# A change to a kernel

A Trainium2 kernel in raw Bass. Each change is traced through the code before it is run; then its result is given, and at the end why.

## The inputs

From the reference program:

~~~python
D_MODEL = 1024
BATCH = 1
SEQ = 512
DEPTH = 2
CHUNK = 64
N_MIXERS = 2
EPS = 1e-6
SSD_EXPAND = 2
SSD_D_INNER = SSD_EXPAND * D_MODEL
SSD_HEAD_DIM = 64
SSD_N_HEADS = SSD_D_INNER // SSD_HEAD_DIM
SSD_N_GROUPS = 8
SSD_HEADS_PER_GROUP = SSD_N_HEADS // SSD_N_GROUPS
SSD_D_STATE = 128
SSD_CONV_W = 4
SSD_BC_DIM = SSD_N_GROUPS * SSD_D_STATE
SSD_CONV_DIM = SSD_D_INNER + 2 * SSD_BC_DIM
SSD_IN_DIM = SSD_D_INNER + SSD_CONV_DIM + SSD_N_HEADS
SC_WIDTH = D_MODEL
SC_CONV_W = 3
FFN_HIDDEN = 2816
FFN_CONV_W = 3
N_SSD_LAYERS = (DEPTH + 1) // 2
N_SC_LAYERS = DEPTH // 2
kernel_name = "hybrid_ssd_shortconv_convffn_sandwich"
_drawn_inputs = setup_inputs
def setup_inputs(seed: int = 0) -> dict:
    key = jax.random.key(seed)
    ks = jax.random.split(key, 20)
    f32 = jnp.float32
    nrm = lambda k, shape, s: jax.random.normal(k, shape, f32) * s
    x = jax.random.normal(ks[0], (BATCH, SEQ, D_MODEL), f32)
    gains = lambda k: 1.0 + nrm(k, (DEPTH, D_MODEL), 0.02)
    dt0 = jnp.exp(jax.random.uniform(ks[8], (N_SSD_LAYERS, SSD_N_HEADS), f32,
                                     np.float32(np.log(1e-3)), np.float32(np.log(1e-1))))
    return {
        "x": x,
        "mix_pre_g": gains(ks[1]),
        "mix_post_g": gains(ks[2]),
        "ffn_pre_g": gains(ks[3]),
        "ffn_post_g": gains(ks[4]),
        "ssd_w_in": nrm(ks[5], (N_SSD_LAYERS, D_MODEL, SSD_IN_DIM), D_MODEL ** -0.5),
        "ssd_conv_w": nrm(ks[6], (N_SSD_LAYERS, SSD_CONV_W, SSD_CONV_DIM), SSD_CONV_W ** -0.5),
        "ssd_conv_b": nrm(ks[7], (N_SSD_LAYERS, SSD_CONV_DIM), 0.01),
        "ssd_dt_bias": dt0 + jnp.log(-jnp.expm1(-dt0)),
        "ssd_A_log": jnp.log(jax.random.uniform(ks[9], (N_SSD_LAYERS, SSD_N_HEADS), f32, 1.0, 16.0)),
        "ssd_D": 1.0 + nrm(ks[10], (N_SSD_LAYERS, SSD_N_HEADS), 0.1),
        "ssd_norm_w": 1.0 + nrm(ks[11], (N_SSD_LAYERS, SSD_D_INNER), 0.02),
        "ssd_w_out": nrm(ks[12], (N_SSD_LAYERS, SSD_D_INNER, D_MODEL), SSD_D_INNER ** -0.5),
        "sc_w_in": nrm(ks[13], (N_SC_LAYERS, D_MODEL, 3 * SC_WIDTH), D_MODEL ** -0.5),
        "sc_conv_w": nrm(ks[14], (N_SC_LAYERS, SC_CONV_W, SC_WIDTH), SC_CONV_W ** -0.5),
        "sc_w_out": nrm(ks[15], (N_SC_LAYERS, SC_WIDTH, D_MODEL), SC_WIDTH ** -0.5),
        "ffn_w_up": nrm(ks[16], (DEPTH, D_MODEL, 2 * FFN_HIDDEN), D_MODEL ** -0.5),
        "ffn_conv_w": nrm(ks[17], (DEPTH, FFN_CONV_W, FFN_HIDDEN), FFN_CONV_W ** -0.5),
        "ffn_conv_b": nrm(ks[18], (DEPTH, FFN_HIDDEN), 0.01),
        "ffn_w_down": nrm(ks[19], (DEPTH, FFN_HIDDEN, D_MODEL), FFN_HIDDEN ** -0.5),
    }
def setup_inputs(seed=0):
    import zlib
    import numpy as np
    out = dict(_drawn_inputs(seed))
    spreads = {}
    factors = {'ffn_post_g': 3.155, 'ssd_conv_b': 3.454, 'ffn_conv_b': 6.286}
    for name, (base, spread) in spreads.items():
        noise = np.random.default_rng([zlib.crc32(name.encode()), seed]).standard_normal(out[name].shape)
        drawn = base * np.exp(spread * noise) if base else spread * noise
        out[name] = __import__('jax').numpy.asarray(drawn.astype(out[name].dtype))
    for name, factor in factors.items():
        out[name] = (out[name] * factor).astype(out[name].dtype)
    return out
~~~

## The kernel

This version passes the check below. Parts that the changes do not touch are left out, as marked.

~~~python
from contextlib import ExitStack, contextmanager
import concourse.bass as bass
from concourse import mybir
F32 = mybir.dt.float32
F32R = mybir.dt.float32r
ALU = mybir.AluOpType
ACT = mybir.ActivationFunctionType
P = 128
EPS = 1e-6
KT = 8
class Tally:
    def __init__(self):
        self.start, self.count, self.per, self.i = 0, 0, 0, None
    def now(self):
        n = self.start + self.count
        return n if self.i is None else self.i * self.per + n
    def up(self, n=1):
        self.count += n
        return self.now()
@contextmanager
def turns(engine, first, end, per):
    for t in per:
        t.start, t.count = t.start + t.count - first * per[t], 0
    with engine.Fori(first, end) as i:
        for t, n in per.items():
            t.i, t.per = i, n
        yield i
        for n, t in enumerate(per):
            assert t.count == t.per, (n, t.count, t.per)
    for t in per:
        t.start, t.count, t.i = t.start + end * t.per, 0, None
def build(nc, x, mix_pre_g, mix_post_g, ffn_pre_g, ffn_post_g, ssd_w_in, ssd_conv_w, ssd_conv_b,
          ssd_dt_bias, ssd_A_log, ssd_D, ssd_norm_w, ssd_w_out, sc_w_in, sc_conv_w, sc_w_out,
          ffn_w_up, ffn_conv_w, ffn_conv_b, ffn_w_down, out):
    _, T, D = x.shape
    C = T // P
    DT = D // P
    DEPTH = mix_pre_g.shape[0]
    INNER = ssd_norm_w.shape[1]
    IT = INNER // P
    HEADS = ssd_D.shape[1]
    GROUPS = 8
    HG = HEADS // GROUPS
    XG = IT // GROUPS
    HX = HG // XG
    HD = P // HX
    STATE = P
    SSD_CW = ssd_conv_w.shape[1]
# ... lines 49 to 51 left out
    HIDDEN = ffn_conv_b.shape[1]
    FT = HIDDEN // P
    CW = ffn_conv_w.shape[1]
    DOWN = [KT, KT, FT - 2 * KT]
# ... lines 56 to 86 left out
    ROWS = [max(at + s.shape[0] for at, s in page) for page in PAGES]
# ... lines 88 to 97 left out
    acs_dram = nc.dram_tensor("acs_dram", [HEADS, T], F32, kind="Internal").ap()
    ctx = ExitStack()
    with ctx:
        def sb(name, shape, dt=F32, stack=ctx):
            return stack.enter_context(nc.sbuf_tensor(name, shape, dt))
        def sem(name):
            return ctx.enter_context(nc.semaphore(name))
        bank = [ctx.enter_context(nc.psum_tensor(f"bank{n}", [P, 512], F32)) for n in range(8)]
        xs = sb("xs", [P, DT, T])
        h_hi, h_lo = sb("h_hi", [P, DT, T], F32R), sb("h_lo", [P, DT, T], F32R)
        w_raw = sb("w_raw", [P, 2, KT, P])
        w_hi, w_lo = sb("w_hi", [P, 2, KT, P], F32R), sb("w_lo", [P, 2, KT, P], F32R)
        ident, ones, tri = sb("ident", [P, P]), sb("ones", [P, P]), sb("tri", [P, P])
        par = sb("par", [P, 4, P])
# ... lines 112 to 117 stand in the diff
            pages = sb("pages", [P, 4, P], stack=start)
        with ExitStack() as ssd:
            y_hi, y_lo = sb("y_hi", [P, IT, T], F32R, ssd), sb("y_lo", [P, IT, T], F32R, ssd)
            acs_tok, dt_tok = sb("acs_tok", [P, C, HEADS], stack=ssd), sb("dt_tok", [P, C, HEADS], stack=ssd)
            d_col = sb("d_col", [P, IT], stack=ssd)
            acs_b = sb("acs_b", [P, HG, T], stack=ssd)
            mask = sb("mask", [P, HG, T], stack=ssd)
            feat = sb("feat", [P, 4, T], stack=ssd)
            pad = sb("pad", [P, 2, SSD_CW - 1 + T], stack=ssd)
            cbm = sb("cbm", [P, T], stack=ssd)
# ... lines 128 to 143 left out
        with ExitStack() as rest:
            hid_hi, hid_lo = sb("hid_hi", [P, FT, T], F32R, rest), sb("hid_lo", [P, FT, T], F32R, rest)
            m = sb("m", [P, DT, T], stack=rest)
            cpad = sb("cpad", [P, CW - 1 + T], stack=rest)
            acc, side, gated = (sb(n, [P, T], stack=rest) for n in ("acc", "side", "gated"))
        with ExitStack() as end:
            out_tok = sb("out_tok", [P, C, D], stack=end)
        x_landed = [sem(f"x_landed{c}") for c in range(C)]
        params_landed, small_landed = sem("params_landed"), sem("small_landed")
        raw_landed = [sem("raw_landed0"), sem("raw_landed1")]
        acs_stored, acs_landed, out_stored = sem("acs_stored"), sem("acs_landed"), sem("out_stored")
        w_hi_done, w_lo_done, unit_done = sem("w_hi_done"), sem("w_lo_done"), sem("unit_done")
        consts_done, x_squared, r_tok_root, r_tok_done = (sem(n) for n in ("consts_done", "x_squared", "r_tok_root", "r_tok_done"))
        xn_ready = sem("xn_ready")
# ... lines 158 to 170 stand in the diff
        out_turned, out_ready = sem("out_turned"), sem("out_ready")
        def one(page_col):
            return par[:, page_col[0], bass.ds(page_col[1], 1)]
        block = ctx.enter_context(nc.Block())
        @block.sync
        def _(sp):
            lo = Tally()
            def load(src, kt=KT, slot=0, free=True):
                n = lo.up()
                if free:
                    sp.wait_ge(w_lo_done, n - 2)
                sp.dma_start(w_raw[:, slot, 0:kt, :], src).then_inc(raw_landed[slot], 16)
            for c in range(C):
                sp.dma_start(x_tok[:, c, :], x[0, c * P:(c + 1) * P, :]).then_inc(x_landed[c], 16)
# ... lines 185 to 231 left out
        def _(pool):
# ... lines 233 to 242 left out
            norms = 0
# ... lines 244 to 255 left out
        def _(act):
            hi, lands, units = Tally(), [Tally(), Tally()], Tally()
            sq, conv, silu, acc_n, gate_n = Tally(), Tally(), Tally(), Tally(), Tally()
            xd, mm_norm, side = Tally(), Tally(), Tally()
            def split(kt=KT):
                slot = hi.count % 2
                n = hi.up()
                act.wait_ge(raw_landed[slot], 16 * lands[slot].up())
                if units.i is not None or units.now() > 0:
                    act.wait_ge(unit_done, units.now())
                nc.scalar.activation(w_hi[:, slot, 0:kt, :], w_raw[:, slot, 0:kt, :], ACT.Copy).then_inc(w_hi_done, 1)
            def unit_ends(kt=KT):
                units.up()
                if kt:
                    split(kt)
                else:
                    act.wait_ge(unit_done, units.now())
            SPLITS = {hi: 1, units: 1, lands[0]: 0.5, lands[1]: 0.5}
            def per(n, **more):
                return {t: int(k * n) for t, k in SPLITS.items()}
# ... lines 276 to 284 stand in the diff
            act.wait_ge(consts_done, 1)
            act.wait_ge(x_squared, C)
            nc.scalar.activation(r_tok[:], sum_sq[:], ACT.Sqrt, bias=eps[:], scale=1.0 / D).then_inc(r_tok_root, 1)
            act.wait_ge(pages_turned, 1)
            for n in range(4):
                last = nc.scalar.copy(par[:, n, 0:ROWS[n]], bank[6][:, n * P:n * P + ROWS[n]])
            last.then_inc(par_done, 1)
# ... lines 292 to 294 left out
            for k in range(DT):
                act.wait_ge(xn_done, k + 1)
                nc.scalar.activation(h_hi[:, k, :], bank[2 + k % 4][:], ACT.Copy, scale=one(col_gain(MIX_PRE, 0, k))).then_inc(h_hi_done, 1)
            split()
            split()
            act.wait_ge(dt_vec, 1)
            nc.scalar.activation(dt_e[:], dt_u[:], ACT.Abs).then_inc(dt_act, 1)
            act.wait_ge(dt_act, 1)
            nc.scalar.activation(dt_e[:], dt_e[:], ACT.Exp, scale=-1.0).then_inc(dt_act, 1)
# ... lines 304 to 316 stand in the diff
                if slot is not None:
                    act.wait_ge(conv_step, conv.now())
                u = mm_of(f)
                nc.scalar.copy(pad[:, f % 2, SSD_CW - 1:], u)
                nc.scalar.activation(feat[:, f, :], u, ACT.Identity, bias=one(col_ssd_b(page_tile)),
                                     scale=one(col_ssd_w(SSD_CW - 1, page_tile))).then_inc(evicted, 1)
# ... lines 323 to 327 left out
            seg, bt, st, ymm, yst = Tally(), Tally(), Tally(), Tally(), Tally()
            exps = Tally()
            exps.up()
            with turns(act, 0, GROUPS, per(6) | {conv: 12, seg: 1, bt: 2, st: 2, yst: 10, sq: 2, exps: EXPS}) as g:
# ... lines 332 to 334 left out
                for j in range(XG):
                    for h in range(HX):
                        rows = slice(h * HD, (h + 1) * HD)
# ... lines 338 to 351 left out
                for j in range(XG):
                    unit_ends()
                    nc.scalar.activation(z_act[:, j, :], bank[j % 2][:], ACT.Silu).then_inc(evicted, 1)
                act.wait_ge(states_mm, st.up())
                nc.scalar.copy(prev[:, 0, :], bank[6][:, 0:HG * HD]).then_inc(prev0_done, 1)
                st.up()
                for j in range(XG):
                    act.wait_ge(y_step, yst.up(4))
                    nc.scalar.activation(y_hi[:, bass.ds(g * XG + j, 1), :], feat[:, 2 + j, :], ACT.Copy,
                                         scale=one(col_norm_w(g * XG + j))).then_inc(y_hi_done, 1)
                    square_of(feat[:, 2 + j, :])
                    yst.up()
            md = Tally()
            def out_proj(o, first):
                for j in range(2):
# ... lines 367 to 373 stand in the diff
            out_proj(0, True)
# ... lines 375 to 381 stand in the diff
                    act.wait_ge(summed, sq.up())
                    nc.scalar.activation(h_hi[:, bass.ds(k, 1), :], xs[:, bass.ds(k, 1), :], ACT.Copy,
                                         scale=one(col_gain(which, layer, k))).then_inc(h_hi_done, 1)
                    nc.scalar.activation(square[:], xs[:, bass.ds(k, 1), :], ACT.Square).then_inc(squared, 1)
            def ffn_up(layer, t, first):
# ... lines 387 to 399 stand in the diff
                for j in range(2):
                    unit_ends(DOWN[2])
                    unit_ends(0 if last and j else DOWN[0])
                    unit_ends(0 if last and j else DOWN[1])
                    nc.scalar.copy(m[:, bass.ds(2 * o + j, 1), :], bank[4 + j][:]).then_inc(m_done, 1)
                    md.up()
                    square_of(bank[4 + j][:])
            for layer in range(DEPTH):
                if layer == 1:
                    boundary(1, MIX_PRE)
# ... lines 410 to 418 stand in the diff
                            unit_ends()
                            conv.up(CW - 1)
                            act.wait_ge(side_step, side.up(3))
                            nc.scalar.activation(hid_hi[:, bass.ds(2 * i + j, 1), :], gated[:], ACT.Copy).then_inc(hid_hi_done, 1)
                    sc_in(0, True)
                    with turns(act, 1, WT // 2, per(6) | {gate_n: 2, conv: 4, side: 6}) as i:
                        sc_in(i, False)
                    sq.up()
                    with turns(act, 0, DT // 4, per(4) | {md: 4, sq: 4}) as i:
                        for j in range(4):
                            unit_ends()
                            nc.scalar.copy(m[:, bass.ds(4 * i + j, 1), :], bank[j][:]).then_inc(m_done, 1)
# ... lines 431 to 433 left out
                ffn_up(layer, 0, True)
                with turns(act, 1, FT // 2, per(4) | {gate_n: 2, conv: 4, side: 4}) as t:
                    ffn_up(layer, t, False)
                sq.up()
                last_turn = 1 if layer == DEPTH - 1 else 0
                with turns(act, 0, DT // 2 - last_turn, per(6) | {md: 2, sq: 2}) as o:
# ... lines 440 to 453 stand in the diff
                dve.wait_ge(w_hi_done, lo.up())
                nc.vector.tensor_tensor(w_lo[:, slot, 0:kt, :], w_raw[:, slot, 0:kt, :],
                                        w_hi[:, slot, 0:kt, :].bitcast(F32), ALU.subtract).then_inc(w_lo_done, 1)
            def unit_ends(kt=KT):
# ... lines 458 to 467 stand in the diff
            for c in range(C):
                nc.vector.tensor_scalar(xn_tok[:, c, :], x_tok[:, c, :], r_tok[:, c:c + 1], None, ALU.mult).then_inc(xn_ready, 1)
            dve.wait_ge(wdt_split, 1)
            nc.vector.tensor_tensor(wdt_lo[:], wdt_raw[:], wdt_hi[:].bitcast(F32), ALU.subtract).then_inc(wdt_split, 1)
            dve.wait_ge(par_done, 1)
            for k in range(DT):
                dve.wait_ge(h_hi_done, hh.up())
                nc.vector.scalar_tensor_tensor(out=h_lo[:, k, :], in0=bank[2 + k % 4][:], scalar=one(col_gain(MIX_PRE, 0, k)),
                                               in1=h_hi[:, k, :].bitcast(F32), op0=ALU.mult, op1=ALU.subtract).then_inc(h_lo_done, 1)
# ... lines 477 to 480 left out
            nc.vector.tensor_tensor(dt_u[:].rearrange(flat, c=C), bank[6][:, 0:C * HEADS].rearrange(flat, c=C),
                                    dt_bias_b[:].unsqueeze(1).to_broadcast([P, C, HEADS]), ALU.add).then_inc(dt_vec, 1)
# ... lines 483 to 486 left out
            nc.vector.scalar_tensor_tensor(out=a_tok[:].rearrange(flat, c=C), in0=dt_tok[:], scalar=-1.0,
                                           in1=a_log_b[:].unsqueeze(1).to_broadcast([P, C, HEADS]),
                                           op0=ALU.mult, op1=ALU.mult).then_inc(dt_vec, 1)
            nc.vector.memset(pad[:, :, 0:SSD_CW - 1], 0.0).then_inc(pads_done, 1)
            dve.wait_ge(small_landed, 64)
            for h in range(HX):
                nc.vector.tensor_copy(d_col[h * HD:(h + 1) * HD, :], d_b[h * HD:(h + 1) * HD, :].rearrange("p (t h) -> p h t", h=HX)[:, h, :])
# ... lines 494 to 500 stand in the diff
            def conv(f, page_tile):
                unit_ends()
                dve.wait_ge(evicted, ev.up())
                for tap in range(SSD_CW - 1):
                    if tap:
                        dve.wait_ge(conv_step, cs.now())
                    nc.vector.scalar_tensor_tensor(out=feat[:, f, :], in0=pad[:, f % 2, tap:tap + T],
                                                   scalar=one(col_ssd_w(tap, page_tile)), in1=feat[:, f, :],
                                                   op0=ALU.mult, op1=ALU.add).then_inc(conv_step, 1)
                    cs.up()
            def by_head(ap):
                return ap.rearrange("p (h e) -> p h e", e=HD)
            with turns(dve, 0, GROUPS, {lo: 6, units: 6, ev: 6, cs: 12, al: 1, sd: 1, ex: EXPS, cb: 1, ms: 2, xt: 2,
                                        st: 2, p0: 1, ss: 4, ym: 2, ys: 10, yh: 2}) as g:
# ... lines 515 to 519 left out
                for h in range(HG):
                    for c in range(C):
                        span = slice(c * P, (c + 1) * P)
                        last = nc.vector.tensor_scalar(mask[:, h, span], acs_b[:, h, span], acs_tok[:, c, bass.ds(g * HG + h, 1)],
# ... lines 524 to 564 left out
                for j in range(XG):
                    dve.wait_ge(y_mm, ym.up())
                    nc.vector.tensor_tensor(e_row[:, j, :], e_row[:, j, :], bank[2 + j][:, P:], ALU.mult).then_inc(y_step, 1)
                    nc.vector.scalar_tensor_tensor(out=feat[:, 2 + j, :], in0=feat[:, 2 + j, :],
                                                   scalar=d_col[:, bass.ds(g * XG + j, 1)], in1=bank[4 + j][:],
                                                   op0=ALU.mult, op1=ALU.add).then_inc(y_step, 1)
                    dve.wait_ge(y_step, ys.up(2))
                    nc.vector.tensor_tensor(feat[:, 2 + j, P:], feat[:, 2 + j, P:], e_row[:, j, :], ALU.add).then_inc(y_step, 1)
                    dve.wait_ge(y_step, ys.up())
                    nc.vector.tensor_tensor(feat[:, 2 + j, :], feat[:, 2 + j, :], z_act[:, j, :], ALU.mult).then_inc(y_step, 1)
                    ys.up()
                    dve.wait_ge(y_hi_done, yh.up())
                    nc.vector.scalar_tensor_tensor(out=y_lo[:, bass.ds(g * XG + j, 1), :], in0=feat[:, 2 + j:3 + j, :],
                                                   scalar=one(col_norm_w(g * XG + j)), in1=y_hi[:, bass.ds(g * XG + j, 1), :].bitcast(F32),
                                                   op0=ALU.mult, op1=ALU.subtract).then_inc(y_step, 1)
                    ys.up()
            def out_proj(o, first):
                for j in range(2):
# ... lines 583 to 589 stand in the diff
                    mdn.up()
            out_proj(0, True)
            with turns(dve, 1, DT // 2, {lo: 4, units: 4, mdn: 2}) as o:
                out_proj(o, False)
# ... lines 594 to 606 stand in the diff
                    nc.vector.scalar_tensor_tensor(out=h_lo[:, bass.ds(k, 1), :], in0=xs[:, bass.ds(k, 1), :],
                                                   scalar=one(col_gain(pre[1], pre[0], k)), in1=h_hi[:, bass.ds(k, 1), :].bitcast(F32),
                                                   op0=ALU.mult, op1=ALU.subtract).then_inc(h_lo_done, 1)
                residual(post[0], post[1], 0)
                with turns(dve, 1, DT, {scaled: 1, xdn: 1, hh: 1}) as k:
# ... lines 612 to 614 left out
            hd, ac, sl, st2 = Tally(), Tally(), Tally(), Tally()
            sl.up(4 * GROUPS)
            def conv_taps(cols):
                dve.wait_ge(acc_done, ac.up())
                for tap in range(CW - 1):
                    if tap:
                        dve.wait_ge(conv_step, cs.now())
                    nc.vector.scalar_tensor_tensor(out=acc[:], in0=cpad[:, tap:tap + T], scalar=one(cols(tap)), in1=acc[:],
                                                   op0=ALU.mult, op1=ALU.add).then_inc(conv_step, 1)
                    cs.up()
            def low_hidden(t):
                dve.wait_ge(hid_hi_done, hd.up())
                nc.vector.tensor_tensor(hid_lo[:, bass.ds(t, 1), :], gated[:].unsqueeze(1), hid_hi[:, bass.ds(t, 1), :].bitcast(F32),
                                        ALU.subtract).then_inc(hid_lo_done, 1)
            def ffn_up(layer, t, first):
# ... lines 630 to 640 stand in the diff
                    dve.wait_ge(silu_done, sl.up())
                    nc.vector.tensor_tensor(gated[:], side[:], acc[:], ALU.mult).then_inc(side_step, 1)
                    st2.up()
                    low_hidden(2 * t + j)
            def sc_in(i, first):
# ... lines 646 to 658 stand in the diff
                    unit_ends()
                    dve.wait_ge(unit_done, units.now())
                    nc.vector.tensor_tensor(side[:], bank[3 * j + 2][:], r_pre[:], ALU.mult).then_inc(side_step, 1)
                    dve.wait_ge(side_step, st2.up())
                    dve.wait_ge(conv_step, cs.now())
                    nc.vector.tensor_tensor(gated[:], side[:], acc[:], ALU.mult).then_inc(side_step, 1)
                    st2.up()
                    low_hidden(2 * i + j)
            for layer in range(DEPTH):
                if layer == 1:
                    boundary((0, FFN_POST), (1, MIX_PRE))
                    sc_in(0, True)
                    with turns(dve, 1, WT // 2, {lo: 6, units: 6, cs: 4, ac: 2, hd: 2, st2: 6}) as i:
                        sc_in(i, False)
# ... lines 673 to 676 left out
                else:
                    nc.vector.memset(cpad[:, 0:CW - 1], 0.0).then_inc(pads_done, 1)
                    dve.wait_ge(pads_done, 2)
                boundary((layer, MIX_POST), (layer, FFN_PRE))
                ffn_up(layer, 0, True)
                with turns(dve, 1, FT // 2, {lo: 4, units: 4, cs: 4, ac: 2, hd: 2, st2: 4, sl: 2}) as t:
                    ffn_up(layer, t, False)
                last_turn = 1 if layer == DEPTH - 1 else 0
                with turns(dve, 0, DT // 2 - last_turn, {lo: 6, units: 6}):
                    for n in range(6):
                        unit_ends(DOWN[(n + 2) % 3])
                if last_turn:
# ... lines 689 to 718 stand in the diff
                last = nc.tensor.transpose(bank[6][:, n * P:n * P + ROWS[n]], pages[0:ROWS[n], n, :], ident[0:ROWS[n], 0:ROWS[n]])
            last.then_inc(pages_turned, 1)
            pe.wait_ge(xn_ready, C)
            for k in range(DT):
                if k >= 4:
                    pe.wait_ge(h_lo_done, k - 3)
# ... lines 725 to 730 stand in the diff
            for c in range(C):
                for k in range(DT):
                    span = slice(c * P, (c + 1) * P)
# ... lines 734 to 762 stand in the diff
                    last = nc.tensor.matmul(bank[2][:, span], feat[:, 0, span], feat[:, 1, span], start=True, stop=True)
                last.then_inc(cb_turned, 1)
                for c in range(C - 1):
                    last = nc.tensor.transpose(bank[3][:, c * P:(c + 1) * P], feat[:, 0, c * P:(c + 1) * P], ident[:])
                last.then_inc(cb_turned, 1)
                group_unit(4)
                for j in range(XG):
                    pe.wait_ge(silu_done, si.up())
                    for c in range(C):
                        last = nc.tensor.transpose(bank[4 + j][:, c * P:(c + 1) * P], feat[:, 2 + j, c * P:(c + 1) * P], ident[:])
                    last.then_inc(x_tok_turned, 1)
                group_unit(5)
                pe.wait_ge(b_tok_done, bt.up())
                pe.wait_ge(xdt_done, xd.up(3))
                for c in range(C - 1):
                    last = nc.tensor.matmul(bank[6 + c // 2][:, c % 2 * HG * HD:(c % 2 + 1) * HG * HD], b_tok[:, c * P:(c + 1) * P],
                                            xdd[:, c, :], start=True, stop=True)
                    if c:
                        last.then_inc(states_mm, 1)
                pe.wait_ge(mask_step, mk.up(2))
                for j in range(XG):
                    for h in range(HX):
                        for c in range(C):
                            cols = slice(j * P + h * HD, j * P + (h + 1) * HD)
                            last = nc.tensor.matmul(bank[4 + j][h * HD:(h + 1) * HD, c * P:(c + 1) * P], xdt[:, c, cols],
                                                    mask[:, j * HX + h, c * P:(c + 1) * P], start=True, stop=True)
                last.then_inc(scan_done, 1)
                pe.wait_ge(prev0_done, bt.now())
                pe.wait_ge(state_step, ss.up(4))
                for j in range(XG):
                    for c in range(1, C):
# ... lines 794 to 846 stand in the diff
                    pe.wait_ge(out_ready, k - 3)
                for c in range(C):
                    last = nc.tensor.transpose(bank[k % 4][:, c * P:(c + 1) * P], xs[:, k, c * P:(c + 1) * P], ident[:])
                last.then_inc(out_turned, 1)
_INS = ["x", "mix_pre_g", "mix_post_g", "ffn_pre_g", "ffn_post_g", "ssd_w_in", "ssd_conv_w", "ssd_conv_b", "ssd_dt_bias",
# ... lines 852 to 867 left out
~~~

## The check

Each version is built for the chip and then run in the instruction-level simulator with its race detector on. The run must end, and the outputs must be finite and agree with the reference within bounds. A version can fail by a data race, a semaphore race, a deadlock, NaN or inf, wrong values, a read of memory that it has not written, or a refusal by the build. The simulator fills memory that was never written with NaN and refuses most reads of bytes that still belong to an earlier tile. The race detector takes semaphore waits and drains, with what follows from them, as order. Queue order serves between TensorE's matmuls and transposes, except in the row-tile case below; on another engine it does not order a compute instruction's write after an earlier compute instruction's read, whatever the distance. It also counts as data races, when nothing orders them, two engines on one PSUM bank and 32-partition quadrant, reads included; two matmuls from different row tiles of one tiling mode into one bank and quadrant; and two Pool instructions in which different Q7 cores both read or both write the same 16 partitions, the cores being counted from each operand's start partition. A wait on an engine's compute instruction covers its earlier compute instructions. Most reads of SBUF or PSUM bytes last written under another tensor's name are refused, padding included.

## Change 1, to the kernel above

~~~diff
--- before.py
+++ after.py
@@ -112,6 +112,7 @@
         eps = sb("eps", [P, 1])
         r_post, r_pre, r_pre2 = sb("r_post", [P, T]), sb("r_pre", [P, T]), sb("r_pre2", [P, T])
         square, total = sb("square", [P, T]), sb("total", [P, T])
+        rms_tok, rms_diag = sb("rms_tok", [P, C]), sb("rms_diag", [P, T])
         with ExitStack() as start:
             x_tok = sb("x_tok", [P, C, D], stack=start)
             xn_tok = sb("xn_tok", [P, C, D], stack=start)
@@ -158,13 +159,14 @@
         xn_done, x_turned, pages_turned, par_done = (sem(n) for n in ("xn_done", "x_turned", "pages_turned", "par_done"))
         dt_mm, dt_act, dt_vec, acs_mm, acs_row_done, acs_tok_done, wdt_split = (
             sem(n) for n in ("dt_mm", "dt_act", "dt_vec", "acs_mm", "acs_row_done", "acs_tok_done", "wdt_split"))
-        h_hi_done, h_lo_done, evicted, pads_done = sem("h_hi_done"), sem("h_lo_done"), sem("evicted"), sem("pads_done")
+        h_hi_done, h_lo_done, evicted, xs_done, pads_done = (sem(n) for n in ("h_hi_done", "h_lo_done", "evicted", "xs_done", "pads_done"))
         seg_done, exps_done, conv_step, silu_done = sem("seg_done"), sem("exps_done"), sem("conv_step"), sem("silu_done")
         cb_turned, b_tok_done, mask_step = sem("cb_turned"), sem("b_tok_done"), sem("mask_step")
         x_tok_turned, xdt_done, states_mm, prev0_done, state_step = (
             sem(n) for n in ("x_tok_turned", "xdt_done", "states_mm", "prev0_done", "state_step"))
         y_mm, y_step, y_hi_done, y_lo_done, scan_done = (sem(n) for n in ("y_mm", "y_step", "y_hi_done", "y_lo_done", "scan_done"))
-        squared, summed, norm_mm, root_done, rstd_done = (sem(n) for n in ("squared", "summed", "norm_mm", "root_done", "rstd_done"))
+        squared, summed, norm_mm, root_done, rstd_step, row_mm, row_done = (
+            sem(n) for n in ("squared", "summed", "norm_mm", "root_done", "rstd_step", "row_mm", "row_done"))
         m_done, scaled_done, x_done = sem("m_done"), sem("scaled_done"), sem("x_done")
         gate_in, acc_done, side_step, hid_hi_done, hid_lo_done = (
             sem(n) for n in ("gate_in", "acc_done", "side_step", "hid_hi_done", "hid_lo_done"))
@@ -276,9 +278,12 @@
             def square_of(src):
                 act.wait_ge(summed, sq.up())
                 nc.scalar.activation(square[:], src, ACT.Square).then_inc(squared, 1)
-            def root(dst, n):
+            def root(n):
                 act.wait_ge(norm_mm, mm_norm.up())
-                nc.scalar.activation(dst, bank[7][:], ACT.Sqrt, bias=eps[:], scale=1.0 / n).then_inc(root_done, 1)
+                nc.scalar.activation(rms_tok[:], bank[6][:, 0:C], ACT.Sqrt, bias=eps[:], scale=1.0 / n).then_inc(root_done, 1)
+            def keep_row(dst):
+                act.wait_ge(row_mm, mm_norm.now())
+                nc.scalar.copy(dst, bank[7][:]).then_inc(row_done, 1)
             for c in range(C):
                 act.wait_ge(x_landed[c], 16)
                 nc.scalar.activation(xn_tok[:, c, :], x_tok[:, c, :], ACT.Square, accum_out=sum_sq[:, c:c + 1]).then_inc(x_squared, 1)
@@ -304,13 +309,13 @@
             nc.scalar.activation(a_log_b[:], a_log_b[:], ACT.Exp).then_inc(dt_act, 1)
             act.wait_ge(dt_act, 3)
             nc.scalar.activation(dt_e[:], dt_e[:], ACT.Ln, bias=1.0).then_inc(dt_act, 1)
-            for k in range(DT):
-                act.wait_ge(x_turned, k + 1)
-                nc.scalar.copy(xs[:, k, :], bank[k % 2][:]).then_inc(evicted, 1)
             act.wait_ge(acs_mm, 1)
             nc.scalar.copy(acs_row[:], bank[7][0:HEADS, :]).then_inc(acs_row_done, 1)
             act.wait_ge(acs_row_done, 1)
             nc.scalar.copy(decay[:, 0, 0:1], eps[:]).then_inc(exps_done, 1)
+            for k in range(DT):
+                act.wait_ge(x_turned, k + 1)
+                nc.scalar.copy(xs[:, k, :], bank[4 + k % 2][:]).then_inc(xs_done, 1)
             act.wait_ge(pads_done, 1)
             def conv_in(slot, page_tile, f):
                 unit_ends()
@@ -367,7 +372,8 @@
                     unit_ends()
                     unit_ends()
                     if first and j == 0:
-                        root(r_post[:], INNER)
+                        root(INNER)
+                        keep_row(r_post[:])
                     act.wait_ge(m_done, md.up())
                     square_of(m[:, bass.ds(2 * o + j, 1), :])
             sq.up()
@@ -375,7 +381,7 @@
             with turns(act, 1, DT // 2, per(4) | {md: 2, sq: 2}) as o:
                 out_proj(o, False)
             def boundary(layer, which):
-                root(r_post[:], D)
+                root(D)
                 sq.up()
                 with turns(act, 0, DT, {xd: 1, sq: 1}) as k:
                     act.wait_ge(x_done, xd.up())
@@ -387,13 +393,16 @@
                 for j in range(2):
                     unit_ends()
                     if first and j == 0:
-                        root(r_pre[:], D)
+                        unit_ends()
+                        root(D)
+                        keep_row(r_pre[:])
                     act.wait_ge(gate_in, gate_n.up())
                     nc.scalar.activation(acc[:], cpad[:, CW - 1:], ACT.Identity, bias=one(col_ffn_b(layer, 2 * t + j)),
                                          scale=one(col_ffn_w(layer, CW - 1, 2 * t + j))).then_inc(acc_done, 1)
                     act.wait_ge(conv_step, conv.up(CW - 1))
                     nc.scalar.activation(acc[:], acc[:], ACT.Silu).then_inc(silu_done, 1)
-                    unit_ends()
+                    if not (first and j == 0):
+                        unit_ends()
                     act.wait_ge(side_step, side.up(2))
                     nc.scalar.activation(hid_hi[:, bass.ds(2 * t + j, 1), :], gated[:], ACT.Copy).then_inc(hid_hi_done, 1)
             def ffn_down(o, last):
@@ -410,9 +419,10 @@
                     def sc_in(i, first):
                         for j in range(2):
                             unit_ends()
+                            unit_ends()
                             if first and j == 0:
-                                root(r_pre[:], D)
-                            unit_ends()
+                                root(D)
+                                keep_row(r_pre[:])
                             act.wait_ge(gate_in, gate_n.up())
                             nc.scalar.activation(acc[:], cpad[:, CW - 1:], ACT.Copy,
                                                  scale=one(col_sc_w(CW - 1, 2 * i + j))).then_inc(acc_done, 1)
@@ -440,14 +450,14 @@
                     ffn_down(o, False)
                 if last_turn:
                     ffn_down(DT // 2 - 1, True)
-            root(r_post[:], D)
+            root(D)
             for k in range(DT):
                 act.wait_ge(out_turned, k + 1)
                 nc.scalar.copy(out_tok[:, :, k * P:(k + 1) * P], bank[k % 4][:].rearrange("p (c l) -> p c l", l=P)).then_inc(out_ready, 1)
         @block.vector
         def _(dve):
             lo, units = Tally(), Tally()
-            ev, cs, hh, xdn, roots, rstd = Tally(), Tally(), Tally(), Tally(), Tally(), Tally()
+            ev, cs, hh, xdn, roots, rs, rows = (Tally() for _ in range(7))
             scaled, mdn = Tally(), Tally()
             def split(kt=KT):
                 slot = lo.count % 2
@@ -458,10 +468,17 @@
                 units.up()
                 if kt:
                     split(kt)
-            def rstd_of(row):
+            def rstd(kept):
                 dve.wait_ge(root_done, roots.up())
-                nc.vector.reciprocal(row, row).then_inc(rstd_done, 1)
-                dve.wait_ge(rstd_done, rstd.up())
+                nc.vector.reciprocal(rms_tok[:], rms_tok[:]).then_inc(rstd_step, 1)
+                dve.wait_ge(rstd_step, rs.up())
+                nc.vector.tensor_tensor(rms_diag[:].rearrange("p (c l) -> p c l", l=P), ident[:].unsqueeze(1).to_broadcast([P, C, P]),
+                                        rms_tok[:].unsqueeze(2).to_broadcast([P, C, P]), ALU.mult).then_inc(rstd_step, 1)
+                rs.up()
+                if kept:
+                    dve.wait_ge(row_done, rows.up())
+                else:
+                    dve.wait_ge(row_mm, roots.now())
             dve.wait_ge(r_tok_root, 1)
             nc.vector.reciprocal(r_tok[:], r_tok[:]).then_inc(r_tok_done, 1)
             dve.wait_ge(r_tok_done, 1)
@@ -494,7 +511,6 @@
             dve.wait_ge(acs_mm, 2)
             nc.vector.tensor_copy(acs_tok[:].rearrange("p c h -> p (c h)"), bank[6][:, 0:C * HEADS]).then_inc(acs_tok_done, 1)
             dve.wait_ge(acs_tok_done, 1)
-            ev.up(DT)
             al, sd, ex, cb, ms, xt, st, p0, ss, ym, ys, yh = (Tally() for _ in range(12))
             ex.up()
             sd.up()
@@ -583,7 +599,7 @@
                     unit_ends()
                     unit_ends()
                     if first and j == 0:
-                        rstd_of(r_post[:])
+                        rstd(True)
                     dve.wait_ge(unit_done, units.now())
                     nc.vector.tensor_tensor(m[:, bass.ds(2 * o + j, 1), :], bank[j][:].unsqueeze(1), r_post[:].unsqueeze(1),
                                             ALU.mult).then_inc(m_done, 1)
@@ -594,13 +610,13 @@
             def residual(layer, which, k):
                 if xdn.i is not None:
                     dve.wait_ge(x_done, xdn.now())
-                nc.vector.tensor_tensor(side[:].unsqueeze(1), m[:, bass.ds(k, 1), :], r_post[:].unsqueeze(1), ALU.mult).then_inc(scaled_done, 1)
+                nc.vector.tensor_tensor(side[:].unsqueeze(1), m[:, bass.ds(k, 1), :], bank[7][:].unsqueeze(1), ALU.mult).then_inc(scaled_done, 1)
                 dve.wait_ge(scaled_done, scaled.up())
                 nc.vector.scalar_tensor_tensor(out=xs[:, bass.ds(k, 1), :], in0=side[:].unsqueeze(1), scalar=one(col_gain(which, layer, k)),
                                                in1=xs[:, bass.ds(k, 1), :], op0=ALU.mult, op1=ALU.add).then_inc(x_done, 1)
                 xdn.up()
             def boundary(post, pre):
-                rstd_of(r_post[:])
+                rstd(False)
                 dve.wait_ge(m_done, mdn.now())
                 def low(k):
                     dve.wait_ge(h_hi_done, hh.up())
@@ -630,11 +646,13 @@
                 for j in range(2):
                     unit_ends()
                     if first and j == 0:
-                        rstd_of(r_pre[:])
+                        unit_ends()
+                        rstd(True)
                     dve.wait_ge(unit_done, units.now())
                     nc.vector.tensor_tensor(cpad[:, CW - 1:], bank[2 * j][:], r_pre[:], ALU.mult).then_inc(gate_in, 1)
                     conv_taps(lambda tap: col_ffn_w(layer, tap, 2 * t + j))
-                    unit_ends()
+                    if not (first and j == 0):
+                        unit_ends()
                     dve.wait_ge(unit_done, units.now())
                     nc.vector.tensor_tensor(side[:], bank[2 * j + 1][:], r_pre[:], ALU.mult).then_inc(side_step, 1)
                     dve.wait_ge(side_step, st2.up())
@@ -646,13 +664,15 @@
                 for j in range(2):
                     unit_ends()
                     if first and j == 0:
-                        rstd_of(r_pre[:])
-                        nc.vector.tensor_tensor(r_pre2[:], r_pre[:], r_pre[:], ALU.mult).then_inc(rstd_done, 1)
-                        dve.wait_ge(rstd_done, rstd.up())
+                        unit_ends()
+                        rstd(True)
+                        nc.vector.tensor_tensor(r_pre2[:], r_pre[:], r_pre[:], ALU.mult).then_inc(rstd_step, 1)
+                        dve.wait_ge(rstd_step, rs.up())
                     dve.wait_ge(unit_done, units.now())
                     nc.vector.tensor_tensor(side[:], bank[3 * j][:], r_pre2[:], ALU.mult).then_inc(side_step, 1)
                     dve.wait_ge(side_step, st2.up())
-                    unit_ends()
+                    if not (first and j == 0):
+                        unit_ends()
                     dve.wait_ge(unit_done, units.now())
                     nc.vector.tensor_tensor(cpad[:, CW - 1:], side[:], bank[3 * j + 1][:], ALU.mult).then_inc(gate_in, 1)
                     conv_taps(lambda tap: col_sc_w(tap, 2 * i + j))
@@ -689,30 +709,43 @@
                     for n in range(6):
                         unit_ends(DOWN[(n + 2) % 3] if n < 4 else 0)
                 mdn.up(DT)
-            rstd_of(r_post[:])
+            rstd(False)
             dve.wait_ge(m_done, mdn.now())
             residual(1, FFN_POST, 0)
             with turns(dve, 1, DT, {scaled: 1, xdn: 1}) as k:
                 residual(1, FFN_POST, k)
         @block.tensor
         def _(pe):
-            lo, sm, hl, norms, xdn = Tally(), Tally(), Tally(), Tally(), Tally()
+            lo, sm, hl, rs, hd = Tally(), Tally(), Tally(), Tally(), Tally()
             def three(dst, wh, wl, xh, xl, start, stop):
                 nc.tensor.matmul(dst, wh, xh, start=start, stop=False)
                 nc.tensor.matmul(dst, wl, xh, start=False, stop=False)
                 return nc.tensor.matmul(dst, wh, xl, start=False, stop=stop)
-            def unit(dst, in_hi, in_lo, kt=KT, k0=0, start=True, stop=True, by_tile=False):
+            def unit(dst, in_hi, in_lo, kt=KT, k0=0, start=True, stop=True, by_tile=None):
                 slot = lo.count % 2
                 pe.wait_ge(w_lo_done, lo.up())
                 for k in range(kt):
                     if by_tile:
-                        pe.wait_ge(h_lo_done, hl.up())
+                        pe.wait_ge(by_tile[0], by_tile[1] + k + 1)
                     last = three(dst, w_hi[:, slot, k, :], w_lo[:, slot, k, :], in_hi[:, k0 + k, :], in_lo[:, k0 + k, :],
                                  start and k == 0, stop and k == kt - 1)
                 last.then_inc(unit_done, 1)
-            def norm(tiles):
+            def two_units(dst0, dst1):
+                pe.wait_ge(w_lo_done, lo.up(2))
+                for k in range(KT):
+                    pe.wait_ge(h_lo_done, hl.up())
+                    for slot, dst in enumerate((dst0, dst1)):
+                        last = three(dst, w_hi[:, slot, k, :], w_lo[:, slot, k, :], h_hi[:, k, :], h_lo[:, k, :], k == 0, k == KT - 1)
+                        if k == KT - 1:
+                            last.then_inc(unit_done, 1)
+            def norm_sum(tiles):
                 pe.wait_ge(summed, sm.up(tiles + 1))
-                nc.tensor.matmul(bank[7][:], ones[:], total[:], start=True, stop=True).then_inc(norm_mm, 1)
+                for c in range(C):
+                    last = nc.tensor.matmul(bank[6][:, c:c + 1], total[:, c * P:(c + 1) * P], ones[:, 0:1], start=True, stop=True)
+                last.then_inc(norm_mm, 1)
+            def norm_row():
+                pe.wait_ge(rstd_step, rs.up(2))
+                nc.tensor.matmul(bank[7][:], ones[:], rms_diag[:], start=True, stop=True).then_inc(row_mm, 1)
             pe.wait_ge(consts_done, 4)
             pe.wait_ge(params_landed, 16 * N_PARAM)
             for n in range(4):
@@ -725,6 +758,12 @@
                 for c in range(C):
                     last = nc.tensor.transpose(bank[2 + k % 4][:, c * P:(c + 1) * P], xn_tok[:, c, k * P:(k + 1) * P], ident[:])
                 last.then_inc(xn_done, 1)
+            ev, si, bt, mk, xd, ss = (Tally() for _ in range(6))
+            def group_unit(n):
+                ev.up()
+                if ev.i is not None or ev.now() > 2:
+                    pe.wait_ge(evicted, ev.now() - 2)
+                unit(bank[n % 2][:], h_hi, h_lo)
             pe.wait_ge(par_done, 1)
             pe.wait_ge(wdt_split, 2)
             pe.wait_ge(h_lo_done, hl.up(DT))
@@ -734,29 +773,25 @@
                     last = three(bank[6][:, c * HEADS:(c + 1) * HEADS], h_hi[:, k, span], h_lo[:, k, span], wdt_hi[:, k, :],
                                  wdt_lo[:, k, :], k == 0, k == DT - 1)
             last.then_inc(dt_mm, 1)
-            for k in range(DT):
-                if k >= 2:
-                    pe.wait_ge(evicted, k - 1)
-                for c in range(C):
-                    last = nc.tensor.transpose(bank[k % 2][:, c * P:(c + 1) * P], x_tok[:, c, k * P:(k + 1) * P], ident[:])
-                last.then_inc(x_turned, 1)
+            group_unit(0)
             pe.wait_ge(dt_vec, 3)
             for c in range(C):
                 last = nc.tensor.matmul(bank[7][0:HEADS, c * P:(c + 1) * P], a_tok[:, c * HEADS:(c + 1) * HEADS], tri[:],
                                         start=True, stop=True)
             last.then_inc(acs_mm, 1)
             nc.tensor.matmul(bank[6][:, 0:C * HEADS], tri[:], a_tok[:], start=True, stop=True).then_inc(acs_mm, 1)
-            pe.wait_ge(acs_tok_done, 1)
+            group_unit(1)
+            for k in range(DT):
+                if k >= 2:
+                    pe.wait_ge(xs_done, k - 1)
+                for c in range(C):
+                    last = nc.tensor.transpose(bank[4 + k % 2][:, c * P:(c + 1) * P], x_tok[:, c, k * P:(k + 1) * P], ident[:])
+                last.then_inc(x_turned, 1)
             pe.wait_ge(acs_row_done, 1)
             nc.tensor.transpose(bank[7][:, 0:P], ident[:], ident[:]).then_inc(scan_done, 1)
-            ev, si, bt, mk, xd, ss, ys = (Tally() for _ in range(7))
-            ev.up(DT)
-            def group_unit(n):
-                pe.wait_ge(evicted, ev.up() - 2)
-                unit(bank[n % 2][:], h_hi, h_lo)
-            with turns(pe, 0, GROUPS, {lo: 6, ev: 6, si: 4, bt: 1, mk: 2, xd: 3, ss: 4}) as g:
-                for n in range(4):
-                    group_unit(n)
+            def group(last_group):
+                group_unit(2)
+                group_unit(3)
                 pe.wait_ge(silu_done, si.up(2))
                 for c in range(C):
                     span = slice(c * P, (c + 1) * P)
@@ -794,53 +829,64 @@
                         last = nc.tensor.matmul(bank[2 + j][:, c * P:(c + 1) * P], prev[:, c - 1, j * P:(j + 1) * P],
                                                 feat[:, 1, c * P:(c + 1) * P], start=True, stop=True)
                     last.then_inc(y_mm, 1)
+                if not last_group:
+                    group_unit(0)
+                    group_unit(1)
+            with turns(pe, 0, GROUPS - 1, {lo: 6, ev: 6, si: 4, bt: 1, mk: 2, xd: 3, ss: 4}):
+                group(False)
+            group(True)
             def out_proj(first):
                 for j in range(2):
+                    if first and j == 0:
+                        pe.wait_ge(y_step, 5 * KT)
                     unit(bank[j][:], y_hi, y_lo, stop=False)
+                    if first and j == 0:
+                        pe.wait_ge(y_step, 5 * IT)
+                    if first and j == 1:
+                        norm_row()
                     unit(bank[j][:], y_hi, y_lo, k0=KT, start=False)
                     if first and j == 0:
-                        norm(IT)
+                        norm_sum(IT)
             pe.wait_ge(evicted, ev.now())
-            pe.wait_ge(y_step, 10 * GROUPS)
             out_proj(True)
             with turns(pe, 1, DT // 2, {lo: 4}):
                 out_proj(False)
-            def ffn_up(first):
+            def up_proj(banks, first):
+                if first:
+                    two_units(bank[0][:], bank[1][:])
+                    norm_sum(DT)
+                    unit(bank[2][:], h_hi, h_lo)
+                    norm_row()
+                for n in range(3 if first else 0, banks):
+                    unit(bank[n][:], h_hi, h_lo)
+            def down_proj(first):
                 for j in range(2):
-                    unit(bank[2 * j][:], h_hi, h_lo, by_tile=first and j == 0)
-                    if first and j == 0:
-                        norm(DT)
-                    unit(bank[2 * j + 1][:], h_hi, h_lo)
-            def sc_in(first):
-                for j in range(2):
-                    unit(bank[3 * j][:], h_hi, h_lo, by_tile=first and j == 0)
-                    if first and j == 0:
-                        norm(DT)
-                    unit(bank[3 * j + 1][:], h_hi, h_lo)
-                    unit(bank[3 * j + 2][:], h_hi, h_lo)
+                    for n, kt in enumerate(DOWN):
+                        if first and j == 0:
+                            pe.wait_ge(hid_lo_done, hidden - FT + n * KT + kt)
+                        unit(bank[4 + j][:], hid_hi, hid_lo, kt=kt, k0=n * KT, start=n == 0, stop=n == 2)
             hidden = 0
             for layer in range(DEPTH):
-                norm(DT)
+                norm_sum(DT)
+                norm_row()
                 if layer == 1:
-                    sc_in(True)
+                    up_proj(6, True)
                     with turns(pe, 1, WT // 2, {lo: 6}):
-                        sc_in(False)
+                        up_proj(6, False)
+                    for i in range(DT):
+                        unit(bank[i % 4][:], hid_hi, hid_lo, by_tile=(hid_lo_done, hidden) if i == 0 else None)
                     hidden += WT
-                    pe.wait_ge(hid_lo_done, hidden)
-                    with turns(pe, 0, DT // 4, {lo: 4}):
-                        for j in range(4):
-                            unit(bank[j][:], hid_hi, hid_lo)
-                    norm(DT)
-                ffn_up(True)
+                    norm_sum(DT)
+                    norm_row()
+                up_proj(4, True)
                 with turns(pe, 1, FT // 2, {lo: 4}):
-                    ffn_up(False)
+                    up_proj(4, False)
                 hidden += FT
-                pe.wait_ge(hid_lo_done, hidden)
-                with turns(pe, 0, DT // 2, {lo: 6}):
-                    for j in range(2):
-                        for n, kt in enumerate(DOWN):
-                            unit(bank[4 + j][:], hid_hi, hid_lo, kt=kt, k0=n * KT, start=n == 0, stop=n == 2)
-            norm(DT)
+                down_proj(True)
+                with turns(pe, 1, DT // 2, {lo: 6}):
+                    down_proj(False)
+            norm_sum(DT)
+            norm_row()
             for k in range(DT):
                 pe.wait_ge(x_done, 3 * DT + k + 1)
                 if k >= 4:
~~~

### Trace

1. The hunks in order.
   - SBUF: adds `rms_tok` [P,C] and `rms_diag` [P,T].
   - Semaphores: adds `xs_done`, `row_mm`, `row_done`. `rstd_done` becomes `rstd_step`.
   - ACT: `root(n)` reads bank 6 columns 0..C-1 into `rms_tok`. `keep_row` copies bank 7.
   - ACT start: the `xs` copies move after `acs_row`, to banks 4/5, counted by `xs_done`.
   - ACT `out_proj`, `boundary`, `ffn_up`, `sc_in`, tail: the new `root`/`keep_row`, with `unit_ends` moved ahead of them.
   - DVE: `rstd(kept)` makes the reciprocal and the diagonal. `ev.up(DT)` goes. `residual` reads bank 7. `sc_in` makes `r_pre2` with an increment on `rstd_step`.
   - PE: `two_units`, `norm_sum`, `norm_row`. `group_unit` is rotated by two units. Narrower waits are used on `y_step` and `hid_lo_done`. The wait on `acs_tok_done` goes.

2. Space. The growth is 2 KiB + 16 B. Some SSD buffers are left out, so the total cannot be formed. The later phase adds up from printed lines to about 199.5 KiB of the roughly 208 usable (the Trainium skill's SBUF page), so that phase fits.

3. Start of PE. Can `group_unit(0)` hang? It needs `w_lo_done` 1. ACT issues `split()` twice before waiting for `dt_vec`. DVE's own splits are in left-out lines. `dt_mm` is incremented before the unit, so DVE is not held on it there. No cycle is visible. The x transposes write banks 4/5, last read by the `h_hi`/`h_lo` steps, and `pe.wait_ge(h_lo_done, hl.up(DT))` covers both since each `h_lo` waits for its `h_hi`. For k=2 the wait is `xs_done` 1, and ACT reaches those copies after `acs_mm`, which PE has already issued.

4. Does dropping `acs_tok_done` free bank 6 too early? The next bank 6 write is the states matmul, behind `silu_done`. ACT's Silu follows DVE's `conv_step`, and DVE's conv follows its `acs_tok` copy. The order holds through that chain.

5. `evicted` counts. The first two units have ev=1,2 and no wait. In turn g, `group_unit(2)` has ev=6g+3 and waits for 6g+1. A turn holds units 2,3,4,5,0,1, which is six. Seven turns give 44, and `group(True)` adds four: 48 = 6×8. ACT no longer increments `evicted` for xs, and DVE's `ev` starts at 0, so all three agree. The next group's units 0 and 1 come after `y_mm`, and need `evicted` 6g+5 and 6g+6, the two z evictions, which ACT makes before its state copy. Nothing circular arises.

6. `out_proj` first trip. `5 * KT` = 40 `y_step` increments are tiles 0..7, the 40th being `y_lo` of tile 7, and each `y_lo` waits for its `y_hi`. `5 * IT` = 80 covers the rest. `norm_sum(IT)` writes bank 6 after 80, behind the state reads. The matmul gives total^T·ones, a [128,1] column per chunk, with each start set and nothing accumulated. ACT and DVE split units 51 and 52 before `root` and `rstd`, so PE passes unit 51 and then `norm_row`. Its wait is `rstd_step` 2: reciprocal 1, diagonal 2. The product ones^T·diag broadcasts the reciprocal to all partitions, so the values are right.

7. `two_units`. It uses slots 0 and 1, and `lo` has an even count after each `turns`. ACT and DVE have both weights ready, both `unit_ends` come before `root`/`rstd`, and unit 3 needs only the first of them. Bank 0 is next written by unit 5 in `ffn_up`; its weight is split by the third `unit_ends`, after DVE has read banks 0 and 1. With six banks, unit 7's split is the fifth. Both are safe.

8. Bank 7 read in `residual`. Is it overwritten early? The next `norm_row` waits for a later `rstd_step`, which DVE issues after its residual turns. That argument depends on the wait value being exact, so the values are counted next.

9. Count `rstd_step` on both sides. PE: `pe.wait_ge(rstd_step, rs.up(2))` for each norm.
   - Norm 1 (`out_proj`): wait 2; DVE 1,2.
   - Norm 2 (layer 0 boundary): wait 4; DVE 3,4.
   - Norm 3 (`up_proj(4, True)`): wait 6; DVE 5,6.
   - Norm 4 (layer 1 first boundary): wait 8; DVE 7,8.
   - Norm 5 (`up_proj(6, True)`): wait 10; DVE 9,10.
   - Then in `sc_in`: `nc.vector.tensor_tensor(r_pre2[:], ...).then_inc(rstd_step, 1)` makes 11, followed by DVE's own `rs.up()`.
   - Norm 6 (boundary after the short conv): PE waits for 12. DVE's reciprocal makes 12, the diagonal write makes 13.

   Does PE count the extra one somewhere? Its `rs` is raised only in `norm_row`. `up_proj`, `down_proj`, the sc output units and the layer loop are all printed, and none touches it.

10. Is norm 6 ordered by something else? PE runs `norm_sum(DT)` and then `norm_row()` with no wait between except `rstd_step` ≥ 12. DVE's reciprocal of `rms_tok` meets that value. DVE then does `dve.wait_ge(rstd_step, rs.up())` and starts writing `rms_diag`, while PE reads `rms_diag[:]` as the moving operand. Nothing orders that write before the read. Norm 7 waits for 14 (again the reciprocal; the diagonal is 15), and norm 8 for 16 (diagonal 17). The last three norms all have the fault. PE would also tend to read the previous norm's diagonal, so values could be wrong as well.

11. Would a hang come first? Every PE wait is too low by one, never too high. `row_mm`: DVE's `roots.now()` and ACT's `mm_norm.now()` match the norm number. `row_done` is raised at norms 1, 3, 5 and 7, each with a kept `rstd`. No hang results.

12. `hid_lo_done`: the short-conv output waits for 22+k+1, all eight in unit 0. `down_proj` waits for the layer's base plus 8, 16, 22. Bank 0's reader in the last `sc_in` trip precedes the split that unit needs. These hold.

13. Weighing. Phases before norm 6 trace clean on the printed lines. The one fault is the uncounted `r_pre2` increment: from norm 6 on, PE's read of `rms_diag` is unordered with DVE's write on every schedule. The race detector should report it before any output is compared. The forecast is a data race.

Verdict before the run: it fails with a data race (chance of passing: 3 in 100).

### Result

The version failed with a data race.

~~~text
RaceCondition: Single-core race (core 0)
READ(rms_diag) without proper synchronization with prior op WRITE(rms_diag) which is DVE instruction #829, but this READ is only synchronized with DVE instructions through #828.
Prior Instruction I-2687 : DVE TensorTensor wait:S[rstd_step]>=12 out=[dt.float32@rms_diag_set:[[512, 128], [1, 512]]] in=[dt.float32@ident_set:[[128, 128], [0, 4], [1, 128]], dt.float32@rms_tok_set:[[4, 128], [1, 4], [0, 128]]] op=AluOpType.mult  update:S[rstd_step]++1
Current Instruction I-4939 :  PE Matmult wait:S[rstd_step]>=12 out=[dt.float32@bank7_set:[[512, 128], [1, 512]]] in=[dt.float32@rms_diag_set:[[512, 128], [1, 512]], dt.float32@ones_set:[[128, 128], [1, 128]]] start_tensor_calc=True stop_tensor_calc=True tile_size=(128, 128) tile_position=(0, 0)  update:S[row_mm]++1
~~~

## Trying a fix

Steps 9 and 10 found this fault. The message is norm 6: PE's `Matmult` reads `rms_diag` at `rstd_step` >= 12, which the reciprocal, DVE #828, supplies, while the diagonal's `TensorTensor`, #829, supplies 13. PE must count the `r_pre2` increment once, after norm 5.

~~~diff
--- before.py
+++ after.py
@@ -872,4 +872,5 @@
                 if layer == 1:
                     up_proj(6, True)
+                    rs.up()
                     with turns(pe, 1, WT // 2, {lo: 6}):
                         up_proj(6, False)
~~~

PE's waits for norms 6, 7 and 8 become 13, 15 and 17, the values at which DVE has written each diagonal; norms 1 to 5 keep theirs. The extra count lies outside every `turns`, and each new value is reached before DVE waits for `row_mm` or `row_done`, so no cycle forms. It adds no space. What remains is a second fault in left-out lines, or numerical error from the rearranged norm. Chance of passing: 88 in 100.

The patched version passed the check.

The pass confirms that one more count on PE's `rs`, after the first `up_proj(6, True)`, is enough for the last three norms. The patch cures the fault: each wait now covers its own diagonal and nothing later, so no overlap and no part of the change is given up. No other printed increment on `rstd_step` lacks a count on PE. The feared second fault and numerical error did not show in the simulator; the patched version was not run on a chip.

## Why change 1 failed

The rule comes from the message and the code: a wait orders only the increments that its value covers. Before the change, the `r_pre2` increment was harmless, because `rstd_done` was waited for on DVE alone, whose own tally counted it, and PE formed the norm straight from `total`.

The fault is real on a chip too. The Trainium skill's overview says engines run in parallel and synchronize only through semaphores, so PE could read the old or a half-written diagonal and form a wrong norm row. Not run.

The trace in hindsight. The forecast was right. Step 9 decided it by counting both sides, and step 10 named the pair that the message prints.

Step 11 is false in "Every PE wait is too low by one": the waits of norms 1 to 5 (2, 4, 6, 8, 10) are exact, and only those of norms 6 to 8 are one short. Its conclusion of no hang stands.

Step 3 left DVE's first splits to unprinted lines. The report at the sixth norm shows that the run did not stall at the start. The failing run stopped at norm 6, so it did not show the faults that step 10 names for norms 7 and 8; the patched version raises all three waits, and it passed.

To carry over. When one semaphore counts several steps per round and another engine waits for it with its own tally, list every increment on it, one-off ones included, and check that the waiter's value at each later round covers the write it reads, and not only the step before.
